# A change to a kernel

A Trainium2 kernel in raw Bass. Each change is traced through the code before it is run; then its result is given, and at the end why.

## The inputs

From the reference program:

~~~python
D_MODEL = 1024
BATCH = 1
SEQ = 2048
DEPTH = 1
DEC_BATCH = 8
DEC_SEQ = 4
PAST_LEN = 16384
PAGE_SIZE = 128
S5_WIDTH = D_MODEL // 2
S5_GROUP = 16
S5_GROUPS = S5_WIDTH // S5_GROUP
S5_STATE = 64
GLA_HEADS = 4
GLA_KEY_WIDTH = D_MODEL // 4
GLA_VAL_WIDTH = D_MODEL // 2
GLA_DK = GLA_KEY_WIDTH // GLA_HEADS
GLA_DV = GLA_VAL_WIDTH // GLA_HEADS
GLA_GATE_RANK = 16
GLA_TAU = 16.0
GLA_CHUNK = 64
D_FF = 4 * D_MODEL
EPS = 1e-6
OFF_U = 0
OFF_Q = OFF_U + S5_WIDTH
OFF_K = OFF_Q + GLA_KEY_WIDTH
OFF_V = OFF_K + GLA_KEY_WIDTH
OFF_R = OFF_V + GLA_VAL_WIDTH
OFF_A = OFF_R + GLA_VAL_WIDTH
OFF_GS = OFF_A + GLA_GATE_RANK
OFF_GG = OFF_GS + D_MODEL
IN_WIDTH = OFF_GG + D_MODEL
kernel_name = "s5_gla_gated_hybrid_step"
_drawn_inputs = setup_inputs
def setup_inputs(seed: int = 0) -> dict:
    key = jax.random.key(seed)
    ks = jax.random.split(key, 32)
    f32 = jnp.float32
    nrm = lambda i, shape, scale: jax.random.normal(ks[i], shape, f32) * scale
    n_idx = jnp.arange(S5_STATE, dtype=f32)[None, :]
    return {
        "x_prompt": nrm(0, (BATCH, SEQ, D_MODEL), 1.0),
        "x_sample": nrm(1, (DEC_BATCH, DEC_SEQ, D_MODEL), 1.0),
        "state_s5_re": nrm(2, (DEC_BATCH, S5_GROUPS, S5_STATE), 1.0),
        "state_s5_im": nrm(3, (DEC_BATCH, S5_GROUPS, S5_STATE), 1.0),
        "state_gla": nrm(4, (DEC_BATCH, GLA_HEADS, GLA_DK, GLA_DV), 0.5),
        "g_mix": 1.0 + nrm(5, (D_MODEL,), 0.02),
        "w_in": nrm(6, (D_MODEL, IN_WIDTH), D_MODEL ** -0.5),
        "lam_re": -0.5 + nrm(7, (S5_GROUPS, S5_STATE), 0.01),
        "lam_im": jnp.pi * n_idx + nrm(8, (S5_GROUPS, S5_STATE), 0.01),
        "log_dt": jax.random.uniform(ks[9], (S5_GROUPS,), f32, math.log(1e-3), math.log(1e-1)),
        "b_re": nrm(10, (S5_GROUPS, S5_STATE, S5_GROUP), (2.0 * S5_GROUP) ** -0.5),
        "b_im": nrm(11, (S5_GROUPS, S5_STATE, S5_GROUP), (2.0 * S5_GROUP) ** -0.5),
        "c_re": nrm(12, (S5_GROUPS, S5_GROUP, S5_STATE), (2.0 * S5_STATE) ** -0.5),
        "c_im": nrm(13, (S5_GROUPS, S5_GROUP, S5_STATE), (2.0 * S5_STATE) ** -0.5),
        "d_skip": nrm(14, (S5_GROUPS, S5_GROUP), 1.0),
        "w_s5_glu": nrm(15, (S5_WIDTH, S5_WIDTH), S5_WIDTH ** -0.5),
        "w_gate_up": nrm(16, (GLA_GATE_RANK, GLA_KEY_WIDTH), GLA_GATE_RANK ** -0.5),
        "b_gate": nrm(17, (GLA_KEY_WIDTH,), 0.01),
        "g_gla_norm": 1.0 + nrm(18, (GLA_DV,), 0.02),
        "w_s5_br": nrm(19, (S5_WIDTH, D_MODEL), S5_WIDTH ** -0.5),
        "w_gla_br": nrm(20, (GLA_VAL_WIDTH, D_MODEL), GLA_VAL_WIDTH ** -0.5),
        "w_out": nrm(21, (D_MODEL, D_MODEL), D_MODEL ** -0.5),
        "g_ffn": 1.0 + nrm(22, (D_MODEL,), 0.02),
        "w_ff1": nrm(23, (D_MODEL, D_FF), D_MODEL ** -0.5),
        "w_ff2": nrm(24, (D_FF, D_MODEL), D_FF ** -0.5),
        "g_final": 1.0 + nrm(25, (D_MODEL,), 0.02),
    }
def setup_inputs(seed=0):
    import zlib
    import numpy as np
    out = dict(_drawn_inputs(seed))
    spreads = {}
    factors = {'lam_re': 4.161, 'b_gate': 8.0, 'g_gla_norm': 8.0, 'g_ffn': 3.249, 'g_final': 2.777}
    for name, (base, spread) in spreads.items():
        noise = np.random.default_rng([zlib.crc32(name.encode()), seed]).standard_normal(out[name].shape)
        drawn = base * np.exp(spread * noise) if base else spread * noise
        out[name] = jnp.asarray(drawn.astype(out[name].dtype))
    for name, factor in factors.items():
        out[name] = (out[name] * factor).astype(out[name].dtype)
    return out
~~~

## The kernel

This version passes the check below. Parts that the changes do not touch are left out, as marked.

~~~python
from contextlib import ExitStack
import concourse.bass as bass
import numpy as np
from concourse import mybir
F32 = mybir.dt.float32
F32R = mybir.dt.float32r
U8 = mybir.dt.uint8
ALU = mybir.AluOpType
ACT = mybir.ActivationFunctionType
P = 128
D_MODEL = 1024
SEQ = 2048
DEC_BATCH, DEC_SEQ = 8, 4
S5_WIDTH, S5_GROUP, S5_GROUPS, S5_STATE = 512, 16, 32, 64
HEADS, DK, DV = 4, 64, 128
# ... lines 16 to 21 left out
TP = SEQ // HALVES
DS = DEC_BATCH // HALVES
DT = DS * DEC_SEQ
N = TP + DT
QS = DEC_BATCH
QT = QS * DEC_SEQ
# ... lines 28 to 30 left out
NB = [len(blocks) for blocks in BLK]
# ... lines 32 to 37 left out
J = 8
PAIRS = S5_GROUPS // 2
# ... lines 40 to 48 left out
C = 128
CHUNKS = TP // C
STEPS = [CHUNKS, CHUNKS + 1]
LEVELS = [64, 32, 16, 8, 4, 2, 1]
# ... lines 53 to 60 stand in the diff
IT_R = IT_M1 + 6
IT_M2 = IT_R + 2
# ... lines 63 to 66 left out
D_JOBS = ([("bg", m) for m in range(4)] + [("glu", m) for m in range(4)] + [("bg", 4), ("bg", 5)]
          + [("bs", 0), ("bg", 6), ("bs", 1), ("bg", 7)] + [("bs", m) for m in range(2, 8)])
# ... lines 69 to 73 left out
GATES_BACK = {2: ("gg", 2), 3: ("gs", 0), 4: ("gg", 4), 5: ("gs", 2), 6: ("gg", 6), 7: ("gs", 4), 8: ("gs", 6)}
# ... lines 75 to 81 left out
    at, step, n = JOB_AT[job[0]]
# ... lines 83 to 106 left out
    assert sum(sum(each) for each in B_EACH[_half]) == 2 * NB[_half] * len(B_JOBS)
    assert sum(C_EACH[_half]) == 2 * NB[_half] * len(C_JOBS)
PARTS = [2 * HEADS, 2 * HEADS + 1]
# ... lines 110 to 115 stand in the diff
A_E, E_W = A_G + 2 * W, 1096
A_END = A_E + E_W
Z_W = 130
# ... lines 119 to 121 left out
X_HI = [A_H, A_Z]
X_LO = [A_H1, A_O]
QKV = [A_Z, A_H1]
WORK = [A_M, A_H]
SIDE = [A_O, A_M]
S_WA, S_WH = 0, 1024
S_LOW, S_GT = 3072, [3072 + W, 0]
S_UP = [5184, 5184 + J * UC[1]]
# ... lines 130 to 137 stand in the diff
S_SMALL = 7488
W_R = S5_GROUPS * UC[1]
Q_V = 4 * W
C_SLOT = [C_W * r for r in range(CR)]
E_VTS = A_E
E_ST = [A_E + HEADS * DV + 2 * YC[1] * x for x in range(2)]
# ... lines 144 to 163 left out
SP_X, SP_OG, SP_Z5, SP_O5, SP_MG, SP_H2, SP_ALL = 0, 8, 12, 16, 20, 28, 36
# ... lines 165 to 178 left out
class Arena:
# ... lines 180 to 186 left out
    def __getitem__(self, key):
        rows, span = key
# ... lines 189 to 193 left out
def build(nc, xT, wpack, wa, wgu_d, vec_d, ident_d, masks_d, dmask_d, s5small, b_d, c_d, cbd_d, dcol_d,
# ... lines 195 to 200 left out
    with ExitStack() as ctx:
# ... lines 202 to 205 left out
        fa, ra = regions("f", F32), regions("r", F32R)
# ... lines 207 to 213 left out
        khT = sb("khT", [P, 256])
# ... lines 215 to 222 left out
        decay = sb("decay", [P, 2, 2 * QS])
# ... lines 224 to 233 left out
        ps = ctx.enter_context(nc.psum_tensor("ps", [P, 8, 512], F32))
# ... lines 235 to 239 left out
        dense_read = [sem("dense0_read"), sem("dense1_read")]
# ... lines 241 to 243 left out
        x_landed = [sem(f"x_landed{k}") for k in range(KT_D)]
# ... lines 245 to 250 left out
        full_ready, hi_ready, split_ready = sem("full_ready"), sem("hi_ready"), sem("split_ready")
        u_pad, u_landed = sem("u_pad"), sem("u_landed")
        u_stored = [sem("u_stored0"), sem("u_stored1")]
# ... lines 254 to 268 left out
        vt_done, vt_ready, kht_done, kht_ready = sem("vt_done"), sem("vt_ready"), sem("kht_done"), sem("kht_ready")
        level_a_done, level_done, att_ready = sem("level_a_done"), sem("level_done"), sem("att_ready")
# ... lines 271 to 284 left out
        def ft(half, at, k=0):
            return tile(fa, half, at, k)
        def rt(half, at, k=0):
            return tile(ra, half, at, k)
        def hf(half, at, k=0):
            return tile(ra, half, at, k).bitcast(F32)
        def fv(at, n):
            return fa[:, at:at + n]
# ... lines 293 to 319 left out
        def qk_chunk(half, first, c, L):
            at = QKV[half] + first * W
            return fa[:, at:at + 2 * W].rearrange("p (t n) -> p t n", t=2)[:, :, c * C:c * C + L]
        def v_chunk(half, c):
# ... lines 324 to 329 stand in the diff
            return 3 + b if n == NORM[0]["y"] else 6 + b % 2
        consts = [(ident[:, :], ident_d), (dcol[:, :], dcol_d)]
        mask_floats = [(fv(A_M, NL * 256 + 512), masks_d)]
        block = ctx.enter_context(nc.Block())
        @block.sync
        def _(sp):
            def gla_gate_back(half, m):
                sp.wait_ge(gg_stored[m % 2], (half * 4 + m // 2 + 1) * 16)
                sp.dma_start(ft(half, X_LO[half], m), gg_dram[m, :, 0:NT[half]]).then_inc(gg_landed[m], 16)
            def s5_gate_back(half, m):
                sp.wait_ge(gs_stored[m % 2], (half * 4 + m // 2 + 1) * 16)
                sp.dma_start(ft(half, X_HI[half], m), gs_dram[m, :, 0:NT[half]]).then_inc(gs_landed[m], 16)
            def first_gate_back(half):
                sp.wait_ge(gg_stored[0], (half * 4 + 1) * 16)
                sp.wait_ge(mul_ready, half * CHUNKS + STEPS[half])
                sp.dma_start(ft(half, A_G, 1), gg_dram[0, :, 0:NT[half]]).then_inc(gg_landed[0], 16)
            def branch_loads(half, n):
                if n == FIRST_GATE:
                    first_gate_back(half)
                elif n == 0:
                    sp.wait_ge(*job_used(half, ("gg", KT_D - 1)))
                    gla_gate_back(half, 1)
                elif n == 1:
                    m, yc = KT_S - 1, YC[half]
                    sp.wait_ge(yrow_read, (half + 1) * TWOS)
                    rows = fv(SIDE[half] + S_Y + m * S_YM[half], J * yc)
                    for j in range(J):
                        sp.dma_start(y_dram[half][m].rearrange("(g h) j c -> j h g c", h=S5_GROUP)[j],
                                     rows[j * 16:(j + 1) * 16, :].rearrange("p (g c) -> p g c", c=yc)).then_inc(yrow3_stored, 16)
                    sp.wait_ge(yrow3_stored, (half + 1) * 16 * J)
                    sp.dma_start(fv(SIDE[half] + S_Y + m * S_YM[half], J * yc), y_dram[half][m].rearrange("p j c -> p (j c)")
                                 ).then_inc(yperm_landed[m], 16)
                elif n in GATES_BACK:
                    kind, m = GATES_BACK[n]
                    for x in (m, m + 1):
                        if kind == "gg":
                            gla_gate_back(half, x)
# ... lines 367 to 372 stand in the diff
                for at in (0, RANK_LO):
                    sp.dma_start(wgu[at:at + RANK, :], wgu_d).then_inc(wgu_landed, 16)
                for dst, src in mask_floats:
                    sp.dma_start(dst, src).then_inc(masks_landed, 16)
                sp.dma_start(fv(SIDE[0] + S_WA, KT_D * P), wa).then_inc(wa_landed, 16)
                sp.dma_start(fv(B_C, 512), b_d).then_inc(bc_landed, 16)
                sp.dma_start(fv(B_C + 512, 512), c_d).then_inc(bc_landed, 16)
                sp.dma_start(fv(B_CBD, 1024), cbd_d).then_inc(cbd_landed, 16)
            for half in range(HALVES):
                for i in range(IT_FF * RING):
                    branch_loads(half, i - JOB_FIRST[JOB["bg", 0]] - RING)
                    k = i - JOB_FIRST[JOB["u", 1]] - RING - RAW
                    if half and 0 <= k < KT_D:
                        sp.wait_ge(y_ready, k + 1)
                        sp.dma_start(yT[0, :, k * N:k * N + TP], ft(0, X_HI[0], k)).then_inc(y_stored, 16)
# ... lines 388 to 390 left out
                    if g >= RAW:
                        sp.wait_ge(w_split[(g - RAW) % RING], (g - RAW) // RING + 1)
                    sp.dma_start(w_raw[:, g % RAW, :], wpack[LOADS[i]]).then_inc(w_landed[g % RAW], 16)
                with sp.Fori(IT_FF, ITERS) as it:
                    for s in range(RING):
                        sp.wait_ge(w_split[(s - RAW) % RING], half * ITERS + it + (1 if s >= RAW else 0))
# ... lines 397 to 399 left out
            for b, (c0, cn) in enumerate(BLK[half]):
                for k in range(0, KT_D, RING):
                    sp.wait_ge(y_ready, KT_D + 2 * b + k // RING + 1)
                    y = fv(X_HI[half] + k * W, RING * W).rearrange("p (k n) -> p k n", n=W)
                    own = min(cn, N - c0)
                    out = [yT[h, :, k * N:(k + RING) * N].rearrange("p (k n) -> p k n", n=N) for h in range(HALVES)]
                    sp.dma_start(out[half][:, :, c0:c0 + own], y[:, :, c0:c0 + own]).then_inc(y_stored, 16)
                    if own < cn:
                        sp.dma_start(out[0][:, :, TP:N], y[:, :, N:W]).then_inc(y_stored, 16)
# ... lines 409 to 427 left out
        def _(pe):
# ... lines 429 to 434 left out
            def tiles_of(half, s, k, total, wh, wl, hi, lo):
                for b, (c0, cn) in enumerate(BLK[half]):
                    ins = three(ps[:, 3 * s + b, 0:cn], wh, wl, hi(k)[:, c0:c0 + cn], lo(k)[:, c0:c0 + cn],
                                k == 0, k == total - 1)
                return ins
            def product(half, s, blocks, hi, lo):
                for n, (place, it) in enumerate(blocks):
                    pe.wait_ge(w_split[place], it + 1)
                    for q in range(4):
# ... lines 444 to 450 stand in the diff
                out = ps[:, block_bank(half, job, b), 0:cn]
                n = NB[half] * j + b
                if x == 0:
                    pe.wait_ge(dense_read[n % 2], BANK_BASE[half] + n // 2)
                place, use = (first + x) % RING, half * ITERS + (first + x) // RING + 1
                if b == 0:
# ... lines 457 to 462 stand in the diff
                    last.then_inc(w_used[place], 1)
                elif first + x == end - 1:
                    last.then_inc(dense_done, 1)
            def dense_block(half, job, b, hi, lo):
                for x in range(JOB_FIRST[JOB[job] + 1] - JOB_FIRST[JOB[job]]):
                    dense(half, job, b, x, hi, lo)
            def dense_tile(half, job, hi, lo):
                for b in range(NB[half]):
                    dense_block(half, job, b, hi, lo)
# ... lines 472 to 482 left out
            def first_pair(half, stage, it, split, hi, lo, between=None):
                for s in range(2):
                    set_free(half, s, stage, 0)
                for n in range(2):
                    for s in range(2):
                        pe.wait_ge(w_split[2 * s + n], it + 1)
                    for q in range(4):
                        k = 4 * n + q
                        if half == 0 and split == SP_X and k == 0:
                            for b, (c0, cn) in enumerate(BLK[0]):
                                pe.wait_ge(split_ready if b else first_split, 1)
# ... lines 494 to 497 left out
                        pe.wait_ge(split_ready, half * SP_ALL + split + k + 1)
# ... lines 499 to 533 left out
            def values(half, m):
                pe.wait_ge(*block_read(half, ("v", m), NB[half] - 1))
                if m >= 2:
                    pe.wait_ge(vt_ready, half * HEADS + m - 1)
# ... lines 538 to 542 left out
                for c in range(CHUNKS):
                    last = pe.transpose(ps[:, bank + c // 4, c % 4 * DV:(c % 4 + 1) * DV], fv(stage + c * C, C), ident[:, :])
                if half:
                    last = pe.transpose(ps[0:QT, bank + 2, 0:DV], fv(stage + TP, QT), ident[:, :])
                last.then_inc(vt_done, 1)
            def gla_keys(half, c):
                L = QT if c == CHUNKS else C
                n = half * CHUNKS + c
                if c == 0:
                    pe.wait_ge(vt_ready, (half + 1) * HEADS)
# ... lines 553 to 559 stand in the diff
                dec = c == CHUNKS
# ... lines 561 to 579 stand in the diff
            def gla_states(half, c):
                pe.wait_ge(s_ready, half * CHUNKS + c + 1)
                for h in range(HEADS):
                    rows, t = rows_of(h)
                    qq = SIDE[half] + S_DE[c % 2] + DE_Q + t * C
                    last = pe.matmul(ps[:, 2 + h, 384:512], fa[rows, qq:qq + C], gla_s[rows, c % 2, t, :],
                                     start=True, stop=False)
                last.then_inc(level_done, 1)
            def gla_own(half, c):
                n, vt = half * CHUNKS + c, v_chunk(half, c)
                pe.wait_ge(att_ready, n + 1)
                pe.wait_ge(s_ready, n + 2)
                for h in range(HEADS):
                    slot = SIDE[half] + S_ATT + (2 * (h % 2) + h // 2) * C
                    last = pe.matmul(ps[:, 2 + h, 384:512], fv(slot, C), fv(vt + h * DV, DV), start=False, stop=True)
                last.then_inc(o_done, 1)
            def gla_sums(half, c):
                n = half * CHUNKS + c
                pe.wait_ge(kht_ready, n + 1)
                vt = v_chunk(half, c)
# ... lines 600 to 606 stand in the diff
                pe.wait_ge(ktm_ready, 1)
                for s in range(QS):
                    for h in range(HEADS):
                        rows, t = rows_of(h)
                        kk, at = SIDE[half] + S_KTM[s // 4] + s % 4 * 256 + h * DK, (s * 2 + t) * DV
                        last = pe.matmul(ps[rows, at // 512, at % 512:at % 512 + DV], fa[0:QT, kk:kk + DK],
                                         fa[0:QT, E_VTS + h * DV:E_VTS + (h + 1) * DV], start=True, stop=True)
                last.then_inc(sup_done, 1)
            def gla_dec_outs(half):
                L, vt = QT, v_chunk(half, CHUNKS)
                pe.wait_ge(att_ready, half * CHUNKS + CHUNKS + 1)
# ... lines 618 to 622 left out
                for t in range(2):
                    for s in range(QS):
                        for h in (2 * t, 2 * t + 1):
                            rows, _ = rows_of(h)
# ... lines 627 to 646 left out
            def s5_rows(half, x):
# ... lines 648 to 655 left out
                def rows(g):
# ... lines 657 to 667 left out
            def output_columns(half, n):
                pe.wait_ge(onorm_ready, half + 1)
                pe.wait_ge(yrow_read, half * TWOS + min(n // 2, HEADS - 1) + 2)
# ... lines 671 to 674 left out
                else:
                    h, part = n // 2, n % 2
# ... lines 677 to 701 left out
            def ff_last(half):
                g, hb = FF_GROUPS - 1, X_LO[half]
                hi, lo = (lambda k: rt(half, hb, k)), (lambda k: rt(half, hb, 4 + k))
# ... lines 705 to 740 left out
            def low_rank(half):
                set_free(half, 0, "gate", 0)
                pe.wait_ge(wa_split, half + 1)
                for k in range(KT_D):
                    at = SIDE[half] + S_WH + k * RANK_W
                    both, high = ra[:, at:at + RANK_W], ra[:, at:at + RANK]
                    hi, lo = rt(half, X_HI[half], k), rt(half, X_LO[half], k)
# ... lines 748 to 757 left out
            for half in range(HALVES):
# ... lines 759 to 827 left out
                for x in range(TWOS):
# ... lines 829 to 831 left out
                    for t in (2 * x, 2 * x + 1):
                        for part in c_parts(half, t):
                            dense(half, *part, x_hi, x_lo)
                        if t == 2 * x:
                            for n in PART_SETS[half][x]:
# ... lines 837 to 845 stand in the diff
                            pe.wait_ge(split_ready, half * SP_ALL + (SP_Z5 if kind == "glu" else SP_O5) + KT_S)
                        dense_tile(half, (kind, m), z_hi, z_lo)
# ... lines 848 to 872 left out
        def _(act):
# ... lines 874 to 901 left out
            def high_parts(half, first, count, src, dst, start=0):
                for k in range(start, count):
                    act.wait_ge(full_ready, full_count(half, first + k + 1))
                    act.activation(rt(half, dst, k), ft(half, src, k), ACT.Copy).then_inc(hi_ready, 1)
            def input_load(half):
                for k in range(0, KT_D, X_PIECE):
                    dst = fv(X_LO[half] + k * W, X_PIECE * W).rearrange("p (k n) -> p k n", n=W)
                    def src(h):
                        return xT[h, :, k * N:(k + X_PIECE) * N].rearrange("p (k n) -> p k n", n=N)
                    act.dma_start(dst[:, :, 0:N], src(half)).then_inc(x_landed[k], 16)
                    act.dma_start(dst[:, :, N:W], src(0)[:, :, TP:N]).then_inc(x_landed[k], 16)
            def first_input():
                for k in range(KT_D):
                    act.dma_start(ft(0, X_LO[0], k), xT[0, :, k * N:k * N + TP]).then_inc(x_landed[k], 16)
# ... lines 916 to 920 left out
            def input_norm(half):
                for k in range(KT_D):
                    if half == 0:
                        act.wait_ge(x_landed[k], 16)
                    elif k % X_PIECE == 0:
                        act.wait_ge(x_landed[k], 32 + (16 if half else 0))
# ... lines 927 to 934 left out
            def u_tile(half, m):
# ... lines 936 to 938 left out
                if m >= 2:
                    act.wait_ge(u_stored[m % 2], (half * 2 + m // 2) * 16)
                for b, (c0, cn) in enumerate(BLK[half]):
                    block_done(half, job, b)
                    pn, src = min(cn, TP - c0), ps[:, block_bank(half, job, b), 0:cn]
                    last = act.activation(up[:, :, c0 // J:(c0 + pn) // J], src[:, 0:pn].rearrange("p (c j) -> p j c", j=J),
                                          ACT.Copy)
                    if pn < cn:
                        dec = src[:, pn:cn].rearrange("p (q j) -> p j q", j=DEC_SEQ)
# ... lines 948 to 967 left out
                act.dma_start(u_dram[half][m].rearrange("p j c -> p (j c)"), fv(at, J * uc)).then_inc(u_stored[m % 2], 16)
            def low_rank_out(half):
                act.wait_ge(low_done, half + 1)
                act.activation(cols(half, fa[0:RANK_W, SIDE[half] + S_LOW:SIDE[half] + S_LOW + NT[half]]),
                               psum_cols(half, 0)[0:RANK_W], ACT.Copy).then_inc(low_ready, 1)
# ... lines 973 to 996 left out
            def s5_pairs_out(x):
# ... lines 998 to 1000 left out
                act.activation(fv(P_STAGE[x // 4] + 512 * (x % 4), 512), ps[:, 4 + x % 2, :], ACT.Copy).then_inc(p_ready, 1)
# ... lines 1002 to 1009 left out
            def value_tile(half, m, b):
                if m >= 2:
                    act.wait_ge(vt_done, half * HEADS + m - 1)
                elif b == 0:
                    act.wait_ge(u_stored[0], (half + 1) * 32)
                    act.wait_ge(u_stored[1], (half + 1) * 32)
                evac_block(half, ("v", m), b, ft(half, SIDE[half] + S_STAGE[m % 2]))
            def values_out(half, m):
                act.wait_ge(vt_done, half * HEADS + m + 1)
# ... lines 1019 to 1023 left out
                rows = fv(at, CHUNKS * HEADS * DV).rearrange("p (a c n) -> p a c n", a=2, c=4)[:, :, :, m * DV:(m + 1) * DV]
                for a in range(2):
                    last = act.activation(rows[:, a], ps[:, bank + a, :].rearrange("p (c n) -> p c n", c=4), ACT.Copy)
                if half:
                    last = act.activation(fa[0:QT, E_VTS + m * DV:E_VTS + (m + 1) * DV], ps[0:QT, bank + 2, 0:DV],
                                          ACT.Copy)
                last.then_inc(vt_ready, 1)
            def exps(half, c):
                act.wait_ge(diff_ready, half * CHUNKS + c + 1)
# ... lines 1033 to 1039 stand in the diff
            def b_out(half, c, place):
                for job, b, x in b_parts(half, c, place):
                    kind, m = job
                    if x == 0:
                        continue
                    if kind == "r":
# ... lines 1046 to 1053 left out
            def gate_out(half, m, b):
                job, stage = ("gs", m), SIDE[half] + S_STAGE[m % 2]
                if b == 0:
                    if m < 2:
                        act.wait_ge(vt_done, half * HEADS + 3 + m)
# ... lines 1059 to 1072 left out
                act.dma_start(fv(WORK[half], S5_GROUPS * uc)[j * 16:(j + 1) * 16, :].rearrange("p (g c) -> p g c", c=uc),
                              u_dram[half].rearrange("m (g h) j c -> j h (m g) c", h=S5_GROUP)[j]).then_inc(u_landed, 16)
            def keys_out(half, c):
# ... lines 1076 to 1082 stand in the diff
                act.wait_ge(o_done, n + 1)
                act.drain()
                at, dec = v_chunk(half, c), c == CHUNKS
                for h in range(HEADS):
                    x, junk = E_MS + c * HEADS + h, E_JUNK + h * DV
                    src = (ps[0:L, 4 + h % 2, 256 + h // 2 * DV:256 + (h // 2 + 1) * DV] if dec
                           else ps[:, 2 + h, 384:512])
                    act.activation(fa[0:L, junk:junk + DV], src, ACT.Square, accum_out=fa[0:L, x:x + 1])
                act.wait_ge(sup_done, n + 1)
                if dec:
# ... lines 1093 to 1105 left out
            def gla(half):
# ... lines 1107 to 1117 left out
                if half:
                    act.wait_ge(o_done, half * CHUNKS + CHUNKS)
                    for x in range(HALVES):
                        act.dma_start(fv(SIDE[half] + S_S0 + x * DEC_W, DEC_W), gladec_d[1 - x]).then_inc(s0_landed, 16)
# ... lines 1122 to 1136 left out
            def y_store(half, m):
                act.wait_ge(yrow_read, half * TWOS + (m + 1) * CR // 2)
                yc = YC[half]
                rows = fv(SIDE[half] + S_Y + m * S_YM[half], J * yc)
                for j in range(J):
                    act.dma_start(y_dram[half][m].rearrange("(g h) j c -> j h g c", h=S5_GROUP)[j],
                                  rows[j * 16:(j + 1) * 16, :].rearrange("p (g c) -> p g c", c=yc)).then_inc(yrow_stored, 16)
# ... lines 1144 to 1148 left out
            def s5(half):
# ... lines 1150 to 1165 left out
                if half:
                    act.wait_ge(s0_ready, 1)
                    for x in range(HALVES):
                        act.dma_start(gla_dec_out[1 - x], fv(SIDE[half] + S_S0 + x * DEC_W, DEC_W)).then_inc(s0_stored, 16)
# ... lines 1170 to 1351 left out
        def _(dve):
            def tt(out, a, b, op):
                return dve.tensor_tensor(out, a, b, op)
# ... lines 1355 to 1421 left out
            def trig():
# ... lines 1423 to 1456 left out
                def times(o, a, b, n):
                    t0, t1 = (fv(B_TMP + 64 * x, PAIRS * n).rearrange("p (k t) -> p k t", k=n) for x in range(2))
                    (orr, oi), (ar, ai) = powers(o, n), powers(a, n)
                    br, bi = (x.to_broadcast([P, n, PAIRS]) for x in powers(b))
# ... lines 1461 to 1471 left out
            def s5_tables():
# ... lines 1473 to 1496 left out
                tt(q_im, q_im, tmp, ALU.subtract).then_inc(q_ready, 1)
# ... lines 1498 to 1517 left out
                for half_t in range(2):
                    t0, n = 8 * half_t, 8
                    part = [P, n, J, S5_GROUP]
# ... lines 1521 to 1555 left out
            def gate_sums(half):
                for t in range(2):
# ... lines 1558 to 1564 left out
                    spans = [(c * C, C) for c in range(CHUNKS)]
# ... lines 1566 to 1570 left out
            def halves(ap, s):
                v = ap.rearrange("p t (b two s) -> p t b two s", two=2, s=s)
                return v[:, :, :, 0, :], v[:, :, :, 1, :]
            def log_sums(c, L):
                return fa[:, A_G:A_G + 2 * W].rearrange("p (t n) -> p t n", t=2)[:, :, c * C:c * C + L]
            def diffs(half, c):
                dec = c == CHUNKS
                L, w, de = QT if dec else C, DEC_SEQ if dec else C, SIDE[half] + S_DE[c % 2]
                b = log_sums(c, L)
# ... lines 1580 to 1587 stand in the diff
                if c >= 2:
                    dve.wait_ge(o_done, half * CHUNKS + c - 1)
                tt(two(de + DE_K, L).rearrange("p t (b s) -> p t b s", s=w),
                   bb[:, :, :, w - 1:w].to_broadcast([P, 2, L // w, w]), bb, ALU.subtract)
                dve.tensor_copy(two(de + DE_Q, L), b).then_inc(diff_ready, 1)
            def products(half, c):
                dec = c == CHUNKS
                L, w, de = QT if dec else C, DEC_SEQ if dec else C, SIDE[half] + S_DE[c % 2]
                q, k = qk_chunk(half, 0, c, L), qk_chunk(half, 2, c, L)
                dve.wait_ge(exp_ready, half * CHUNKS + c + 1)
                dve.tensor_copy(decay[:, c % 2, 0:2 * L // w],
# ... lines 1599 to 1606 stand in the diff
            def weights(half, dec, some, diagonal):
                L = QT if dec else C
# ... lines 1609 to 1627 stand in the diff
                    dve.wait_ge(level_a_done, half * CHUNKS + c + 1)
                    weights(half, False, range(4), False)
                    dve.wait_ge(level_done, n0 + c + 1)
                    weights(half, False, range(4, NL), True)
                    dve.wait_ge(sup_done, n0 + c + 1)
# ... lines 1633 to 1639 stand in the diff
                        products(half, c + 1)
                    if c + 2 < STEPS[half]:
                        diffs(half, c + 2)
# ... lines 1643 to 1645 left out
                dve.memset(fv(SIDE[half] + S_ATT, HEADS * QT), 0.0)
                de, qm = SIDE[half] + S_DE[0] + DE_Q, SIDE[half] + S_QM
                dve.memset(fv(qm, 2 * QS * QT), 0.0)
                dve.drain()
                for t in range(2):
                    own = fv(qm + t * QS * QT, QS * (QT + DEC_SEQ)).rearrange("p (s n) -> p s n", s=QS)[:, :, 0:DEC_SEQ]
# ... lines 1652 to 1655 left out
                dve.wait_ge(kht_ready, n0 + CHUNKS + 1)
# ... lines 1657 to 1663 left out
                for s in range(QS):
                    for t in range(2):
                        col = (s * 2 + t) * DV
# ... lines 1667 to 1733 left out
            def times_r(half, n):
# ... lines 1735 to 1742 left out
                h, part = n // 2, n % 2
                r = r_tile(half, h)[:, 512 * part:512 * (part + 1)]
                dve.scalar_tensor_tensor(r, ps[:, n % 2, :], gain, r, ALU.mult, ALU.mult).then_inc(ocols_read, 1)
            def s5(half):
# ... lines 1747 to 1749 left out
                else:
                    dve.wait_ge(s5dec_landed, 32)
# ... lines 1752 to 1758 stand in the diff
                        dve.wait_ge(silu_ready, half + 1)
                    for n in PART_SETS[half][x - 1] if x else ():
# ... lines 1761 to 1783 left out
            def branches(half):
# ... lines 1785 to 1804 left out
                def merge_low_block(m, b):
                    (c0, cn), y, hi, lo = (BLK[half][b], ft(half, X_LO[half], m), hf(half, WORK[half], m),
                                           rt(half, X_LO[half], m))
                    dve.wait_ge(hi_ready, half * SP_ALL + SP_MG + m + 1)
                    last = tt(lo[:, c0:c0 + cn], y[:, c0:c0 + cn], hi[:, c0:c0 + cn], ALU.subtract)
                    if b == NB[half] - 1:
                        last.then_inc(split_ready, 1)
# ... lines 1812 to 1853 left out
            def hidden(half, g, par):
                for q in range(4):
# ... lines 1856 to 1863 left out
                    tt(rt(half, hb, 4 + q), r, hf(half, hb, q), ALU.subtract).then_inc(hidden_split, 1)
# ... lines 1865 to 1873 left out
            for half in range(HALVES):
                if half == 0:
# ... lines 1876 to 1885 left out
                    for b, (c0, cn) in enumerate(BLK[0]):
                        dve.wait_ge(hi_ready if b else first_hi, 1)
                        tt(x_lo[:, c0:c0 + cn], x[:, c0:c0 + cn], x_hi[:, c0:c0 + cn], ALU.subtract
                           ).then_inc(split_ready if b else first_split, 1)
# ... lines 1890 to 1894 left out
                    for x, l in enumerate(DEC_LEVELS + [NL]):
                        L = C if l == NL else C // 2
                        src = fa[0:QT, A_M + l * 256:A_M + l * 256 + 4 * L].rearrange("p (a n) -> p a n", a=4)
# ... lines 1898 to 1927 left out
                    output_scale(half - 1)
                gate_sums(half)
                if half == 0:
                    s5_kernels()
                    dve.wait_ge(tp_stored, 32)
                dve.memset(fv(SIDE[half] + S_ATT, HEADS * C), 0.0)
                if half == 0:
                    dve.memset(gla_s[:, 0, :, :], 0.0).then_inc(s_ready, 1)
                diffs(half, 0)
                diffs(half, 1)
                products(half, 0)
                gla(half)
                s5(half)
                branches(half)
                dve.wait_ge(res_landed, (48 if half else 16) * KT_D)
                for m in range(KT_D + 1):
# ... lines 1944 to 1946 left out
                    if m:
                        k = m - 1
                        dve.wait_ge(hi_ready, half * SP_ALL + SP_H2 + k + 1)
                        dve.scalar_tensor_tensor(rt(half, SIDE[half], k), ft(half, X_HI[half], k), vec[:, V_FFN + k:V_FFN + k + 1],
                                                 hf(half, QKV[half], k), ALU.mult, ALU.subtract).then_inc(split_ready, 1)
# ... lines 1952 to 2011 left out
def lay_out(a):
    f = np.float32
    def halves(prompt, sample):
        xp = prompt.reshape(HALVES, TP, D_MODEL)
        xs = sample.reshape(HALVES, DT, D_MODEL)
        x = np.concatenate([xp, xs], axis=1)
        x = x.reshape(HALVES, N, KT_D, P).transpose(0, 3, 2, 1)
        return np.ascontiguousarray(x.reshape(HALVES, P, KT_D * N))
# ... lines 2020 to 2044 left out
    for at, g in ((V_MIX, "g_mix"), (V_FFN, "g_ffn"), (V_FIN, "g_final")):
# ... lines 2046 to 2056 left out
        out.append(np.tile(np.eye(L, dtype=bool), (1, 4)))
# ... lines 2058 to 2085 left out
def kernel(**inputs):
# ... lines 2087 to 2099 left out
    sp = got["s5_prompt"].reshape(2, S5_STATE, 2, PAIRS).transpose(2, 3, 0, 1).reshape(2, 1, S5_GROUPS, S5_STATE)
# ... lines 2101 to 2106 left out
~~~

## The check

Each version is built for the chip and then run in the instruction-level simulator with its race detector on. The run must end, and the outputs must be finite and agree with the reference within bounds. A version can fail by a data race, a semaphore race, a deadlock, NaN or inf, wrong values, a read of memory that it has not written, or a refusal by the build. The simulator fills memory that was never written with NaN and refuses most reads of bytes that still belong to an earlier tile. The race detector takes semaphore waits and drains, with what follows from them, as order. Queue order serves between TensorE's matmuls and transposes, except in the row-tile case below; on another engine it does not order a compute instruction's write after an earlier compute instruction's read, whatever the distance. It also counts as data races, when nothing orders them, two engines on one PSUM bank and 32-partition quadrant, reads included; two matmuls from different row tiles of one tiling mode into one bank and quadrant; and two Pool instructions in which different Q7 cores both read or both write the same 16 partitions, the cores being counted from each operand's start partition. A wait on an engine's compute instruction covers its earlier compute instructions. Most reads of SBUF or PSUM bytes last written under another tensor's name are refused, padding included.

## Change 1, to the kernel above

~~~diff
--- before.py
+++ after.py
@@ -53,8 +53,9 @@
 NL = len(LEVELS)
 DEC_LEVELS = [l for l, s in enumerate(LEVELS) if 2 * s <= DEC_SEQ]
 DEC_W = QS // 2 * 2 * DV
-DE_K, DE_Q = NL * 2 * C, (NL + 1) * 2 * C
-DE_W = (NL + 2) * 2 * C
+DE_L = (NL - 1) * 2 * C
+DE_K, DE_Q = DE_L + C, DE_L + 3 * C
+DE_W = DE_L + 5 * C
 IT_A = 0
 IT_GLU = IT_A + 6
 IT_M1 = IT_GLU + 1
@@ -110,6 +111,7 @@
 PART_SETS = [[[], [0, 1], [2, 3], [4, 5], [6, 7] + extra, [], [], []] for extra in ([], [8])]
 PARTS_BASE = [0, PARTS[0]]
 OG_HIGH = [11, 11, 12, 12]
+OG_LOW = [6, 6, 7, 7]
 RT = 8 * W
 A_H, A_H1, A_O, A_Z, A_M = 0, RT, 2 * RT, 3 * RT, 4 * RT
 A_G = 5 * RT
@@ -130,8 +132,9 @@
 S_STAGE = [6336, 6336 + W]
 S_R3 = 5280
 S_DE = [0, DE_W]
-S_ATT = 2 * DE_W
-S_S0, S_KTM, S_QM = DE_W, [S_STAGE[1], 0], S_ATT + HEADS * QT
+S_QQ = 2 * DE_W
+S_ATT = S_QQ + 3 * C
+S_S0, S_KTM, S_QM = DE_W, [S_STAGE[1], 0], 1024
 S_Y, S_YM = 0, [W, J * YC[1]]
 S_TMP = 4352
 S_W2 = [4352 + 260 * q for q in range(2)]
@@ -324,6 +327,10 @@
             return E_VTS if c == CHUNKS else QKV[half] + Q_V + c * HEADS * DV
         def two(at, L):
             return fv(at, 2 * L).rearrange("p (t n) -> p t n", t=2)
+        def level_at(dec, l):
+            return DE_K + 2 * QT * (1 + DEC_LEVELS.index(l)) if dec else l * 2 * C
+        def queries(half, t, L):
+            return SIDE[half] + S_QQ + t * 3 * (L // 2)
         def levels(dec):
             return DEC_LEVELS if dec else range(NL)
         def sum_bank(n, b):
@@ -367,6 +374,8 @@
                         else:
                             s5_gate_back(half, x)
             def first_loads():
+                for landed in x_landed:
+                    sp.wait_ge(landed, 16)
                 for dst, src in consts:
                     sp.dma_start(dst, src).then_inc(const_landed, 16)
                 sp.wait_ge(ones_ready, 1)
@@ -444,7 +453,7 @@
                         last = tiles_of(half, s, 4 * n + q, 4 * len(blocks), w_hi[:, place, q * P:(q + 1) * P],
                                         w_lo[:, place, q * P:(q + 1) * P], hi, lo)
                     last.then_inc(w_used[place], 1)
-            def dense(half, job, b, x, hi, lo):
+            def dense(half, job, b, x, hi, lo, part=None):
                 j = JOB[job]
                 first, end = JOB_FIRST[j], JOB_FIRST[j + 1]
                 c0, cn = BLK[half][b]
@@ -457,6 +466,8 @@
                     pe.wait_ge(w_split[place], use)
                 for q in range(4):
                     k = 4 * x + q
+                    if part is not None:
+                        pe.wait_ge(split_ready, half * SP_ALL + part + k + 1)
                     last = three(out, w_hi[:, place, q * P:(q + 1) * P], w_lo[:, place, q * P:(q + 1) * P],
                                  hi(k)[:, c0:c0 + cn], lo(k)[:, c0:c0 + cn], k == 0, k == 4 * (end - first) - 1)
                 if b == NB[half] - 1:
@@ -553,7 +564,7 @@
                 pe.wait_ge(mul_ready, n + 1)
                 pe.wait_ge(o_read, n)
                 for t in range(2):
-                    last = pe.transpose(ps[0:L, 4 + t, 256:256 + P],
+                    last = pe.transpose(ps[0:L, 2 + t, 256:256 + P],
                                         fv(SIDE[half] + S_DE[c % 2] + DE_K + t * L, L), ident[:, :])
                 last.then_inc(kht_done, 1)
             def gla_levels(half, c):
@@ -561,19 +572,22 @@
                 L, n, de = QT if dec else C, half * CHUNKS + c, SIDE[half] + S_DE[c % 2]
                 pe.wait_ge(att_ready, n)
                 for l in levels(dec):
+                    if l == NL - 1:
+                        continue
                     for h in range(HEADS):
                         rows, t = rows_of(h)
-                        col, at = l * 128 + t * (L // 2), de + l * 256 + t * L
+                        col, at = l * 128 + t * (L // 2), de + level_at(dec, l) + t * L
                         right = fa[rows, at:at + L].rearrange("p (b two s) -> p b two s", two=2, s=LEVELS[l])[:, :, 1, :]
                         last = pe.matmul(ps[0:L - LEVELS[l], 2 * (col // 512) + h % 2, col % 512:col % 512 + L // 2],
                                          fa[rows, at:at + L - LEVELS[l]], right, start=True, stop=True)
                     if l == 3:
                         last.then_inc(level_a_done, 1)
-                q, k = qk_chunk(half, 0, c, L), qk_chunk(half, 2, c, L)
+                k, w = qk_chunk(half, 2, c, L), L + L // 2
                 pe.wait_ge(kht_ready, n + 1)
                 for h in range(HEADS):
                     rows, t = rows_of(h)
-                    last = pe.matmul(ps[0:L, 4 + h % 2, t * L:t * L + L], k[rows, t, :], q[rows, t, :],
+                    at = queries(half, t, L)
+                    last = pe.matmul(ps[0:L, 4 + h % 2, t * w:t * w + w], k[rows, t, :], fa[rows, at:at + w],
                                      start=True, stop=True)
                 if dec:
                     last.then_inc(level_done, 1)
@@ -600,7 +614,7 @@
                 for h in range(HEADS):
                     rows, t = rows_of(h)
                     kk = h * DK
-                    last = pe.matmul(ps[rows, 4 + t, 256:256 + DV], khT[:, kk:kk + DK],
+                    last = pe.matmul(ps[rows, 2 + t, 256:256 + DV], khT[:, kk:kk + DK],
                                      fv(vt + h * DV, DV), start=True, stop=True)
                 last.then_inc(sup_done, 1)
             def gla_dec_sums(half):
@@ -837,9 +851,12 @@
                                 output_columns(half, n)
                 og_hi, og_lo = (lambda k: rt(half, QKV[half] + Q_V, k)), (lambda k: r_tile_lo(half, k))
                 z_hi, z_lo = (lambda k: rt(half, QKV[half], k)), (lambda k: rt(half, SIDE[half], k))
-                pe.wait_ge(split_ready, half * SP_ALL + SP_OG + HEADS)
                 for kind, m in D_JOBS:
-                    if kind == "bg":
+                    if kind == "bg" and m == 0:
+                        dense(half, ("bg", 0), 0, 0, og_hi, og_lo, SP_OG)
+                        for b in range(1, NB[half]):
+                            dense_block(half, ("bg", 0), b, og_hi, og_lo)
+                    elif kind == "bg":
                         dense_tile(half, ("bg", m), og_hi, og_lo)
                     else:
                         if m == 0:
@@ -1033,7 +1050,7 @@
                 de = SIDE[half] + S_DE[c % 2]
                 spans = [(0, DE_W)]
                 if c == CHUNKS:
-                    spans = [(l * 256, 2 * QT) for l in DEC_LEVELS] + [(DE_K, 2 * QT), (DE_Q, 2 * QT)]
+                    spans = [(DE_K, 2 * QT * len(DEC_LEVELS) + QT), (DE_Q, 2 * QT)]
                 for at, w in spans:
                     last = act.activation(fv(de + at, w), fv(de + at, w), ACT.Exp)
                 last.then_inc(exp_ready, 1)
@@ -1076,7 +1093,7 @@
                 L, n = QT if c == CHUNKS else C, half * CHUNKS + c
                 act.wait_ge(kht_done, n + 1)
                 act.wait_ge(sup_done, n)
-                act.activation(khT[0:L, :].rearrange("p (t n) -> p t n", t=2), ps[0:L, 4:6, 256:256 + P], ACT.Copy
+                act.activation(khT[0:L, :].rearrange("p (t n) -> p t n", t=2), ps[0:L, 2:4, 256:256 + P], ACT.Copy
                                ).then_inc(kht_ready, 1)
             def outs_read(half, c):
                 L, n = QT if c == CHUNKS else C, half * CHUNKS + c
@@ -1580,8 +1597,11 @@
                 for l in levels(dec):
                     s = LEVELS[l]
                     bl, br = halves(b, s)
+                    if l == NL - 1:
+                        tt(two(de + level_at(dec, l), L // 2), br[:, :, :, 0], bl[:, :, :, 0], ALU.subtract)
+                        continue
                     mid = bl[:, :, :, s - 1:s].to_broadcast([P, 2, L // (2 * s), s])
-                    left, right = halves(two(de + l * 256, L), s)
+                    left, right = halves(two(de + level_at(dec, l), L), s)
                     tt(right, br, mid, ALU.subtract)
                     tt(left, mid, bl, ALU.subtract)
                 bb = b.rearrange("p t (b s) -> p t b s", s=w)
@@ -1599,8 +1619,13 @@
                                 fv(de + DE_Q, 2 * L).rearrange("p (b s) -> p b s", s=w)[:, :, w - 1])
                 dve.drain()
                 tt(two(de + DE_K, L), two(de + DE_K, L), k, ALU.mult)
+                qq = fv(queries(half, 0, L), 3 * L).rearrange("p (t n) -> p t n", t=2)
+                dve.tensor_copy(qq[:, :, 0:L], q)
                 for l in levels(dec):
-                    left, right = halves(two(de + l * 256, L), LEVELS[l])
+                    if l == NL - 1:
+                        tt(qq[:, :, L:L + L // 2], two(de + level_at(dec, l), L // 2), halves(q, 1)[1][:, :, :, 0], ALU.mult)
+                        continue
+                    left, right = halves(two(de + level_at(dec, l), L), LEVELS[l])
                     tt(right, right, halves(q, LEVELS[l])[1], ALU.mult)
                     tt(left, left, halves(k, LEVELS[l])[0], ALU.mult)
                 tt(two(de + DE_Q, L), two(de + DE_Q, L), q, ALU.mult).then_inc(mul_ready, 1)
@@ -1609,19 +1634,24 @@
                 mk = dmask if dec else masks
                 at = SIDE[half] + S_ATT
                 att = fa[0:L, at:at + 4 * L]
+                own = ps[0:L, 4:6, 0:3 * L].rearrange("p a (t n) -> p a t n", t=2)
                 for l in some:
                     s, x = LEVELS[l], list(levels(dec)).index(l)
                     out = att.rearrange("p (a b two s) -> p a b two s", a=2, two=2, s=s)[:, :, :, 1, :]
                     m = mk[0:L, x * 2 * L:(x + 1) * 2 * L].rearrange("p (a b s) -> p a b s", a=2, s=s)
                     bank, col = 2 * (l * 128 // 512), l * 128 % 512
                     src = ps[0:L, bank:bank + 2, col:col + L].rearrange("p a (b s) -> p a b s", s=s)
+                    if l == NL - 1:
+                        out = att.rearrange("p (a t b two) -> p a t b two", a=2, t=2, two=2)[:, :, :, :, 1]
+                        m = mk[0:L, x * 2 * L:(x + 1) * 2 * L].rearrange("p (a t b) -> p a t b", a=2, t=2)
+                        src = own[:, :, :, L:L + L // 2]
                     dve.copy_predicated(out, m, src)
                     dve.drain()
                 if diagonal:
                     x = len(levels(dec)) * 2 * L
-                    dve.copy_predicated(att.rearrange("p (a n) -> p a n", a=2),
-                                        mk[0:L, x:x + 4 * L].rearrange("p (a n) -> p a n", a=2),
-                                        ps[0:L, 4:6, 0:2 * L]).then_inc(att_ready, 1)
+                    dve.copy_predicated(att.rearrange("p (a t n) -> p a t n", a=2, t=2),
+                                        mk[0:L, x:x + 4 * L].rearrange("p (a t n) -> p a t n", a=2, t=2),
+                                        own[:, :, :, 0:L]).then_inc(att_ready, 1)
             def gla(half):
                 n0 = half * CHUNKS
                 for c in range(CHUNKS):
@@ -1633,7 +1663,7 @@
                     dve.wait_ge(o_done, n0 + c)
                     for t in range(2):
                         last = dve.scalar_tensor_tensor(gla_s[:, 1 - c % 2, t, :], gla_s[:, c % 2, t, :],
-                                                        decay[:, c % 2, t:t + 1], ps[:, 4 + t, 256:256 + DV],
+                                                        decay[:, c % 2, t:t + 1], ps[:, 2 + t, 256:256 + DV],
                                                         ALU.mult, ALU.add)
                     last.then_inc(s_ready, 1)
                     if c + 1 < STEPS[half]:
@@ -1752,7 +1782,7 @@
                 for x in range(TWOS):
                     s5_two(half, x)
                     for h in range(HEADS):
-                        if x == (OG_HIGH[h] + 1) // 2:
+                        if x == OG_LOW[h]:
                             low_part(half, SP_OG + h, r_tile(half, h), hf(half, QKV[half] + Q_V, h), r_tile_lo(half, h))
                     if x == 0:
                         norm_rows(half)
~~~

### Trace

1. Hunks in order, no judgement.
 - Constants: `DE_L`, `DE_K`, `DE_Q`, `DE_W` shrink the slot of differences. `OG_LOW` is new.
 - `S_QQ` is new, `S_ATT` moves, and `S_QM` becomes 1024.
 - `level_at` and `queries` are new helpers.
 - `first_loads` waits on every `x_landed`.
 - `dense` gains `part`, with waits on `split_ready`.
 - `gla_keys`: transposes move from banks 4,5 to banks 2,3, columns 256:384.
 - `gla_levels`: the last level leaves the loop, and the own product becomes `w = L + L//2` columns in banks 4,5.
 - `gla_sums`: output moves to banks 2,3, columns 256:384.
 - The D jobs replace one wait with per-k waits.
 - `exps` spans, `keys_out` source `ps[0:L, 2:4, 256:256 + P]`, `diffs`, `products`, `weights`, the state update's source, and the DVE order of `low_part`.

2. Layout with C=128, NL=7. DE_L=1536, DE_K=1664, DE_Q=1920, DE_W=2176. Levels 0..5 fill 0..1536. Level 6 at `l * 2 * C` = 1536 takes `two(..., 64)`, 128 wide, to 1664. K is 1664..1920 and Q is 1920..2176. Each byte of `spans = [(0, DE_W)]` is written in `diffs`, so the Exp reads nothing unwritten.
 Decode (QT=32, DEC_LEVELS=[5,6]): level 5 at 1664+64=1728..1792, and level 6 at 1792..1824. The span (1664, 64*2+32=160) ends at 1824, and Q is 1920..1984. These agree.

3. Side region. S_DE[1] is 2176..4352, S_QQ is 4352..4736, and S_ATT is 4736..5248. S_S0 is 2176..4224 and does not reach S_QQ. Decode S_QM is 1024..1536, above KTM[1] (0..1024) and below K at 1664. It covers old levels of chunk 6, whose PE reads precede the `level_done` that DVE waited on.
 Does S_ATT meet another tenant? `S_UP` starts at 5184, so 64 columns overlap now where the old end was 5120. The u stores leave from `u_tile`. The lines placing `up` and those of `gate_sums` that could order the memset after `u_stored` are left out. This remains possible, not shown.

4. Is the single `S_QQ` buffer overwritten too early? `products(c+1)` runs on DVE after `dve.wait_ge(level_done, n0 + c + 1)`. That increment sits on the last matmul of `gla_states`, or in decode of `gla_levels`. If states are issued after levels, as the waits imply, the own product has finished reading. It closes on that wait.

5. Algebra of the last level. With s=1, `mid` equals `bl`, so the old left factor was k times exp(0). The new right factor is q_odd·exp(b_odd−b_even), which multiplies raw k in the own product. Columns: w=192, t=0 at 0..192, t=1 at 192..384, under 512 and clear of the states' 384:512. `own` reads `0:3*L` as (t n), n=192, and takes 0:128 and 128:192. `out` with (a t b two) picks the odd queries; the mask has 2·128 columns = 2·2·64. Shapes agree. Row parity h%2 still goes with bank parity, so row tiles do not share a bank.

6. `first_loads` waits: `first_input` increments each `x_landed[k]` by 16 with a plain DMA. No wait stands inside its loop, so SP passes unless left-out ACT lines ahead of it depend on SP. Nothing printed shows a cycle.

7. D waits: `dense(half, ("bg", 0), 0, 0, og_hi, og_lo, SP_OG)` handles k=0..3 and waits for SP_OG+1..+4. DVE adds these at x=6,6,7,7, and `OG_HIGH` parts 11,11,12,12 come no later than those units. `SP_Z5`=12 follows SP_OG+4. Later blocks follow the same waits in PE order. Counts agree.

8. Accumulation bits. States open groups in banks 2..5 with `start=True`, and `gla_own` adds with `start=False`. As the Trainium skill's PSUM page states, a first matmul clears the bits of the whole bank over the quadrants written. Do sums in banks 2,3 clear states? Previously sums wrote banks 4,5, where heads 2 and 3 had the same exposure. The passing values imply sums are not between the two. The PE call order is left out, but the hazard is not new in kind.

9. Now banks 2,3 over time in one chunk, c=0, half 0 (n=0). PE: `pe.transpose(ps[0:L, 2 + t, 256:256 + P]` writes banks 2,3, and its last increments `kht_done` to 1. ACT: `act.wait_ge(kht_done, n + 1)`, then reads `ps[0:L, 2:4, 256:256 + P]` and increments `kht_ready`.
 PE in `gla_levels`: `pe.wait_ge(att_ready, n)` with n=0 passes. The loop writes bank `2 * (col // 512) + h % 2`. For l=0..3, col is below 512: banks 0,1. For l=4, col=512 or 576: banks 2,3, columns 0..128. For l=5, banks 2,3, columns 128..256. Only after the loop comes `pe.wait_ge(kht_ready, n + 1)`.

10. Must keys precede levels? The wait on `kht_ready` inside levels can be met only if `gla_keys(c)` was issued earlier on PE, so yes. What orders the level-4 write after the ACT read? `att_ready` at n belongs to the previous chunk. `o_read` at n and `mul_ready` at n+1 are met in keys, before the copy starts. No wait in the level loop names an ACT instruction at or after `keys_out(c)`.
 Before the change the copy read banks 4,5, and the wait before the own product guarded exactly those banks. The wait stayed while the banks moved.

11. Middle trip c=4, n=4: `att_ready`≥4 is old and `kht_ready`≥5 stands after the loop; the same gap. Decode c=8: l=5 gives col=640, bank 2+h%2, again before the wait. Dense blocks between keys and levels could add an order through an ACT evacuation issued after the copy, but the main loop is left out. No printed line of `gla_keys` or `gla_levels` does so. Disjoint columns do not help: the PSUM page says two engines on one bank and quadrant collide, reads included.

12. Other moved accesses. DVE reads the sums in banks 2,3 after `sup_done`, and `gla_own` waits `s_ready` at n+2, so this closes. Levels 4 and 5 are read after `level_done`, by which time sums, if earlier, are finished. The next `gla_keys` waits `o_read`, which follows own.

13. Weighing. Layout, algebra and counts hold as far as printed. The S_ATT/S_UP overlap is possible but hidden. The strongest fault is ACT's key copy out of banks 2,3 against PE's level 4 and 5 writes to the same banks, from the first chunk on. The forecast is a data race as a PSUM bank conflict, with the left-out PE loop as the only doubt.

Verdict before the run: it fails with a data race (chance of passing: 20 in 100).

### Result

The version failed with a data race.

~~~text
RaceCondition: Single-core race (core 0)
WRITE(f_m_53) without proper synchronization with prior op READ(f_m_53) that updates u_stored0 to 64, but this WRITE only waited on u_stored0 >= 48. The prior op is SDMA packets on HWDGE queue of Activation (qActDynamicHW) engines 0,1,2,3,4,5,6,7,8,9,10,11,12,13,14,15 (#107 on engine 0).
Prior Instruction I-14110 : ACT DMACopy wait:S[dense0_read]>=58 out=[dt.float32@u_scratch1_set+294912:[[1152, 128], [1, 1152]]] in=[dt.float32@f_m_53_set+5184:[[8448, 128], [1, 1152]]] queue=qActDynamicHW mode=Copy oob_is_err=True cce_op=AluOpType.bypass single_packet=False ant_dge_precooked=True  update:S[u_stored0]+=16
Current Instruction I-16506 : DVE Memset out=[dt.float32@f_m_53_set+4736:[[8448, 128], [1, 512]]] mode=Const constant=0 
~~~

## Trying a fix

Step 3 named this overlap: in half 1, the memset at 4736:5248 meets the current ACT store read from 5184. Its wait covers `u_stored0` only to 48, while that store raises it to 64. `dve.wait_ge(u_stored[0], (half + 1) * 32)` supplies completion.

~~~diff
--- before.py
+++ after.py
@@ -1961,4 +1961,5 @@
                     s5_kernels()
                     dve.wait_ge(tp_stored, 32)
+                dve.wait_ge(u_stored[0], (half + 1) * 32)
                 dve.memset(fv(SIDE[half] + S_ATT, HEADS * C), 0.0)
                 if half == 0:
~~~

Each half issues two stores on `u_stored[0]`, so the wait asks for 32 and then 64, as `value_tile` already does. The stores likely precede everything that needs the memset, so a deadlock is unlikely. Half 0 appears to have run its chunks cleanly. The remaining risk is the decode chunk in half 1, where step 11's bank 2 and 3 gap or the new `S_QM` place could still show. Chance of passing: 77 in 100.

The patched version failed with a data race.

~~~text
PsumBankConflict: PSUM bank conflict (core 0): Activation READ(ps) and the earlier PE WRITE(ps) both use PSUM bank 2, partitions 0-31, and nothing orders them: the earlier instruction is PE instruction #8284 and engine Activation is only synchronized with PE instructions through #8281. Two engines may not access one 2048-byte PSUM bank within the same 32-partition quadrant at the same time, reads included and whether or not their bytes overlap (here partitions 0-29 on PE and 0-31 on Activation): the bank is one single-ported RAM per partition and the hardware does not arbitrate. On trn2 the NEFF runs to completion and NRT reports TRAINIUM_NC_ERROR_TYPE_PSUM_COLLISION (NRT_EXEC_COMPLETED_WITH_ERR, code 1004), a colliding read can return corrupted data and a colliding Activation or DVE write is mostly dropped; measured for every pairing of a PE write, an Activation read or write and a DVE read or write in one block, clean across quadrants and across banks. Order the two with a semaphore wait, or put them on different banks. (neuron-cc's scheduler fences such pairs, in a pass concourse 
~~~

### A second try, on top of the first

The first cause held: the memset race is gone, and the fault of step 10, with the decode write that step 11 lists, now shows. In bank 2 the earlier PE write, #8284, covers partitions 0-29. With `QT` = 32 that is `L - LEVELS[l]` = 32 - 2, so decode level 5: its column 640 selects bank 2 + `h % 2`. The Activation read of partitions 0-31 fits `keys_out`, which reads `ps[0:L, 2:4, 256:256 + P]` and is synchronized with PE only through #8281, likely the transposes. The change moved that copy from banks 4 and 5 but left `kht_ready` after the level loop. The repair can order the decode level 5 write to banks 2 and 3 after the copy. The wait moved ahead of the loop does so for prompt levels 4 and 5 too.

~~~diff
--- before.py
+++ after.py
@@ -572,4 +572,5 @@
                 L, n, de = QT if dec else C, half * CHUNKS + c, SIDE[half] + S_DE[c % 2]
                 pe.wait_ge(att_ready, n)
+                pe.wait_ge(kht_ready, n + 1)
                 for l in levels(dec):
                     if l == NL - 1:
@@ -584,5 +585,4 @@
                         last.then_inc(level_a_done, 1)
                 k, w = qk_chunk(half, 2, c, L), L + L // 2
-                pe.wait_ge(kht_ready, n + 1)
                 for h in range(HEADS):
                     rows, t = rows_of(h)
~~~

The copy increments `kht_ready` to n + 1, so its read of banks 2 and 3 ends before any level matmul of that chunk. The wait moves only past matmuls, and nothing printed makes `keys_out` depend on them: a deadlock would need an ACT line ahead of it waiting, directly or through another engine, on `level_a_done`. The remaining risk is a later decode fault, in `S_QM` at 1024 or in the D job waits, that this one still hid. Chance of passing: 80 in 100.

The patched version passed the check.

The runs confirm both faults: each message was gone once its wait was in place. The patched version passes, though it was not run on a chip. Both waits cure. The second also stands before prompt levels 0 to 3, which write banks 0 and 1, and no run shows that prompt levels 4 and 5 need it.

## Why change 1 failed

The check decides the first fault: a VectorE write over bytes that an earlier ACT DMA reads needs a wait from which that DMA's completion follows. Before the change `S_ATT` ended at 5120, and 64 free columns kept it clear of `S_UP`. A chip has no other order either: a late store would send zeros to `u_dram`.

The second rule is that of step 11, on a bank and quadrant shared by two engines; separate banks protected decode level 5 before.

The trace in hindsight. The forecast of a data race was right, but its weighing put the key copy first. Step 3 had the reported overlap with the right numbers and left it "possible, not shown".

The key copy was a second, real fault in decode, as step 11 says of c=8. The same step's "the same gap" for c=4 and step 13's "from the first chunk on" are not borne out. The first run got through half 0, and the second reached decode in half 1, with no report on a prompt chunk, so left-out lines likely order those.

Steps 6, 7 and 8 rested partly on left-out order. The patched version keeps their lines and passes, so the faults they considered are not there.

To carry over. When a layout constant moves a buffer, compare its new end with every neighbour in the region, and for each new overlap look for an order between the new write and every earlier use of those bytes; for a DMA on SP or ACT and a compute write, that takes a wait from which the DMA's completion follows. With none printed, rank it as a likely race. When an access moves to another PSUM bank, check that waits order it against each access of another engine to the same quadrants of the new bank, in decode as well as in prompt chunks. The wait that guarded the old bank may stand too late for the new one.
